# A change to a kernel

A Trainium2 kernel in Tile. Each change is traced through the code before it is run; then its result is given, and at the end why.

## The inputs

From the reference program:

~~~python
D_MODEL = 2048
BATCH = 1
SEQ = 512
DEPTH = 1
D_HGRN = D_MODEL // 2
HGRN_HEAD_DIM = 128
HGRN_HEADS = D_HGRN // HGRN_HEAD_DIM
D_POOL = D_MODEL - D_HGRN
POOL_WINDOWS = (2, 4, 8, 16)
POOL_GROUPS = len(POOL_WINDOWS)
POOL_GROUP_DIM = D_POOL // POOL_GROUPS
D_MIX = D_HGRN + D_POOL
D_IN = 4 * D_HGRN + D_POOL
D_FF = ((8 * D_MODEL // 3 + 255) // 256) * 256
CONV_WIDTH = 3
CHUNK = 64
N_MOD = 6
EPS = 1e-6
kernel_name = 'hymba_style_hgrn2_pool_hybrid'
_drawn_inputs = setup_inputs
def setup_inputs(seed: int = 0):
    key = jax.random.key(seed)
    ks = jax.random.split(key, 17)
    f32 = jnp.float32
    def nrm(k, shape, scale):
        return jax.random.normal(k, shape, f32) * scale
    def gain(k, shape):
        return 1.0 + 0.02 * jax.random.normal(k, shape, f32)
    return {
        'x': nrm(ks[0], (BATCH, SEQ, D_MODEL), 1.0),
        'c': nrm(ks[1], (BATCH, D_MODEL), 1.0),
        'ada_w': nrm(ks[2], (DEPTH, D_MODEL, N_MOD * D_MODEL), 0.5 * D_MODEL ** -0.5),
        'ada_b': nrm(ks[3], (DEPTH, N_MOD * D_MODEL), 0.01),
        'mix_norm_g': gain(ks[4], (DEPTH, D_MODEL)),
        'w_in': nrm(ks[5], (DEPTH, D_MODEL, D_IN), D_MODEL ** -0.5),
        'hgrn_lower_bounds': nrm(ks[6], (DEPTH, D_HGRN), 0.1),
        'hgrn_norm_g': gain(ks[7], (DEPTH, HGRN_HEAD_DIM)),
        'pool_w': nrm(ks[8], (DEPTH, POOL_GROUPS, POOL_GROUP_DIM, POOL_GROUP_DIM), POOL_GROUP_DIM ** -0.5),
        'pool_scale': gain(ks[9], (DEPTH, D_POOL)),
        'w_out': nrm(ks[10], (DEPTH, D_MIX, D_MODEL), D_MIX ** -0.5),
        'ffn_norm_g': gain(ks[11], (DEPTH, D_MODEL)),
        'w_up': nrm(ks[12], (DEPTH, D_MODEL, 2 * D_FF), D_MODEL ** -0.5),
        'conv_w': nrm(ks[13], (DEPTH, CONV_WIDTH, D_FF), CONV_WIDTH ** -0.5),
        'conv_b': nrm(ks[14], (DEPTH, D_FF), 0.01),
        'w_down': nrm(ks[15], (DEPTH, D_FF, D_MODEL), D_FF ** -0.5),
        'final_norm_g': gain(ks[16], (D_MODEL,)),
    }
def setup_inputs(seed=0):
    import zlib
    import numpy as np
    out = dict(_drawn_inputs(seed))
    spreads = {}
    factors = {'ada_b': 4.686,
     'mix_norm_g': 8.0,
     'hgrn_norm_g': 28.116,
     'pool_scale': 24.282,
     'ffn_norm_g': 23.299,
     'conv_b': 64.0,
     'final_norm_g': 8.374}
    for name, (base, spread) in spreads.items():
        noise = np.random.default_rng([zlib.crc32(name.encode()), seed]).standard_normal(out[name].shape)
        drawn = base * np.exp(spread * noise) if base else spread * noise
        out[name] = jnp.asarray(drawn.astype(out[name].dtype))
    for name, factor in factors.items():
        out[name] = (out[name] * factor).astype(out[name].dtype)
    return out
~~~

## The kernel

This version passes the check below. Lines that stand in the diff are not repeated here, as marked.

~~~python
# ... lines 1 to 4 stand in the diff
from concourse._compat import with_exitstack
F32 = mybir.dt.float32
F32R = mybir.dt.float32r
U8 = mybir.dt.uint8
AF = mybir.ActivationFunctionType
ALU = mybir.AluOpType
P = 128
T = 512
KT = 16
# ... lines 14 to 42 stand in the diff
        return ph.tile([P, T], F32, tag="sm", name="sm")
    cs = cp.tile([P, C_N], F32, name="cs")
    nc.sync.dma_start(cs, cst)
    mk = cp.tile([P, len(MASKED) * 256], U8, name="mk")
    ident = cs[:, C_ID:C_ID + P]
    eps = cp.tile([P, 1], F32, name="eps")
    V.memset(eps, EPS)
    ones_m = cp.tile([P, P], F32, name="ones_m")
    V.memset(ones_m, 1.0 / (P * KT))
    ones_h = cp.tile([P, P], F32, name="ones_h")
    V.memset(ones_h, 1.0 / (P * P))
    ca = [rp.tile([P, U], F32, tag="raw", name="ca") for _ in range(2)]
    for i in range(2):
# ... lines 56 to 77 stand in the diff
    V.tensor_tensor(lp, lp, lr, op=ALU.mult)
    V.tensor_tensor(lbt, lp, lp, op=ALU.subtract)
# ... lines 80 to 116 stand in the diff
        E.matmul(o, wL, mH, start=False, stop=stop)
    def rstd_of(ps):
        r = tt()
        A.activation(r, ps, AF.Ln, bias=eps)
        A.activation(r, r, AF.Exp, scale=-0.5)
        return r
    def split(src, pool=False):
        h = hp.tile([P, T], F32R, tag="hh", name="hh")
        l = hp.tile([P, T], F32R, tag="hl", name="hl")
# ... lines 126 to 418 stand in the diff
    for k in range(KT):
        t = tt()
# ... lines 421 to 463 stand in the diff
    for f in range(KT):
        (G if f % 3 == 2 else V).tensor_tensor(x1[f], x1[f], rb, op=ALU.mult)
        nc.sync.dma_start(out[f], x1[f])
def _layout(inputs):
    import numpy as np
    def ac(a):
        return np.ascontiguousarray(a)
    def cols(v):
        return v.reshape(-1, P).T
    x = ac(inputs["x"][0].T).reshape(KT, P, T)
    ada = ac(inputs["ada_w"][0].T).reshape(96, P, KT * P)
    def std(w):
        k, f = w.shape
        w = w.reshape(2, k // 2 // P, P, f // P, P).transpose(3, 0, 2, 1, 4)
        return ac(w).reshape(2 * (f // P), P, U)
    w = inputs["w_in"][0]
    seg = [w[:, i * 1024:(i + 1) * 1024] for i in range(5)]
    qf = np.stack([seg[0].reshape(2048, NH, P), seg[1].reshape(2048, NH, P)], axis=2)
# ... lines 482 to 488 stand in the diff
    w_up = std(np.stack([inputs["w_up"][0][:, :NJ * P].reshape(2048, NJ, P),
                         inputs["w_up"][0][:, NJ * P:].reshape(2048, NJ, P)], axis=2).reshape(2048, 2 * NJ * P))
    w_down = ac(inputs["w_down"][0].reshape(NJ, P, KT, P).transpose(2, 1, 0, 3)).reshape(KT, P, NJ * P)
    cw = inputs["conv_w"][0]
    t = np.arange(16)
    cst = np.concatenate([
        cols(inputs["mix_norm_g"][0]), cols(inputs["ada_b"][0]), cols(inputs["ffn_norm_g"][0]),
        cols(inputs["final_norm_g"]), cols(inputs["hgrn_lower_bounds"][0]), cols(inputs["hgrn_norm_g"][0]),
        cols(inputs["pool_scale"][0]), cols(cw[0]), cols(cw[1]), cols(cw[2]), cols(inputs["conv_b"][0]),
        np.eye(P, dtype=np.float32), np.broadcast_to((1.0 / (t + 1)).astype(np.float32), (P, 16)),
    ], axis=1)
    s = np.arange(P)[:, None]
    ms = []
    for h in MASKED:
        j = np.arange(64)[None, :]
# ... lines 504 to 510 stand in the diff
    import concourse.tile as _tile
    from concourse import mybir as _mybir
    from concourse.bass_utils import run_bass_kernel_spmd as _run
    nc = _bacc.Bacc("TRN2", target_bir_lowering=False, num_devices=1)
    arrays, args = {}, []
    for i, a in enumerate(_layout({k: _np.asarray(v) for k, v in inputs.items()})):
        arrays[f"in_{i}_dram"] = a
        args.append(nc.dram_tensor(f"in_{i}_dram", a.shape, _mybir.dt.from_np(a.dtype), kind="ExternalInput").ap())
    args.append(nc.dram_tensor("out_0_dram", (KT, P, T), F32, kind="ExternalOutput").ap())
    with _tile.TileContext(nc) as tc:
        trunk_kernel(tc, *args)
    r = _run(nc, [arrays], core_ids=[0])
    o = _np.asarray(r.results[0]["out_0_dram"])
    return _np.ascontiguousarray(o.reshape(KT * P, T).T).reshape(1, T, KT * P)
~~~

## The check

Each version is built for the chip and then run in the instruction-level simulator with its race detector on. The run must end, and the outputs must be finite and agree with the reference within bounds. A version can fail by a data race, a semaphore race, a deadlock, NaN or inf, wrong values, a read of memory that it has not written, or a refusal by the build. The simulator fills memory that was never written with NaN and refuses most reads of bytes that still belong to an earlier tile. Tile gives a tile its slot at its first write; tiles of one tag take their slots in the order in which the code first writes them, while other ready work may be reordered; a deadlock over slots is found when the kernel is built.

## Change 1, to the kernel above

~~~diff
--- before.py
+++ after.py
@@ -1,4 +1,5 @@
 from contextlib import ExitStack
+from functools import partial
 import concourse.bass as bass
 import concourse.tile as tile
 from concourse import mybir
@@ -14,29 +15,32 @@
 NH = 8
 NCH = T // P
 NJ = 44
-JCH = (9, 9, 9, 9, 8)
+JCH = (8, 8, 8, 8, 8, 4)
 TW = T + 16
 EPS = 1e-6
 LEVELS = (1, 2, 4, 8, 16, 32, 64)
 MASKED = (1, 2, 4, 8, 16)
 U = 1024
+BORD = [0, 1, 2, 3, 8, 9, 10, 11, 4, 5, 12, 13, 6, 7, 14, 15]
 C_G1, C_AB, C_G2, C_FG = 0, 16, 112, 128
 C_LB, C_NG, C_PS, C_CW, C_CB = 144, 152, 153, 161, 293
 C_ID, C_IC, C_N = 337, 465, 481
 @with_exitstack
-def trunk_kernel(ctx: ExitStack, tc: tile.TileContext, x, c, ada, w_in, pool_w, w_out, w_up, w_down, cst, msk, out):
+def trunk_kernel(ctx: ExitStack, tc: tile.TileContext, x, c, ada, w_in, w_qft, pool_w, w_out, w_up, w_down, cst, msk, out):
     nc = tc.nc
     V, A, G, E = nc.vector, nc.scalar, nc.gpsimd, nc.tensor
     cp = ctx.enter_context(tc.tile_pool(name="cp", bufs=1))
     sp = ctx.enter_context(tc.tile_pool(name="sp", bufs=1))
-    tp = ctx.enter_context(tc.tile_pool(name="tp", bufs=39))
+    tp = ctx.enter_context(tc.tile_pool(name="tp", bufs=40))
     hp = ctx.enter_context(tc.tile_pool(name="hp", bufs=16))
-    rp = ctx.enter_context(tc.tile_pool(name="rp", bufs=8))
-    wp = ctx.enter_context(tc.tile_pool(name="wp", bufs=3))
-    pm = ctx.enter_context(tc.tile_pool(name="pm", bufs=5, space=bass.MemoryType.PSUM))
-    ph = ctx.enter_context(tc.tile_pool(name="ph", bufs=3, space=bass.MemoryType.PSUM))
+    rp = ctx.enter_context(tc.tile_pool(name="rp", bufs=6))
+    wp = ctx.enter_context(tc.tile_pool(name="wp", bufs=4))
+    pm = ctx.enter_context(tc.tile_pool(name="pm", bufs=4, space=bass.MemoryType.PSUM))
+    ph = ctx.enter_context(tc.tile_pool(name="ph", bufs=4, space=bass.MemoryType.PSUM))
     def tt(dt=F32, n=T):
         return tp.tile([P, TW], dt, tag="t", name="t")[:, :n]
+    def th():
+        return sp.tile([P, 256], F32, tag="th", bufs=6, name="th")
     def mm_ps():
         return pm.tile([P, T], F32, tag="mm", name="mm")
     def sm_ps():
@@ -56,22 +60,12 @@
         nc.sync.dma_start(ca[i], c[:, i * U:(i + 1) * U].partition_broadcast(P))
     for i in range(2):
         A.activation(ca[i], ca[i], AF.Silu)
-    xs = []
-    for k in range(KT):
-        t = tt()
-        nc.sync.dma_start(t, x[k])
-        xs.append(t)
-    mf = tt(n=len(MASKED) * 64)
-    nc.sync.dma_start(mf, msk)
-    for i in range(len(MASKED)):
-        V.tensor_copy(mk[:, i * 256:(i + 1) * 256].rearrange("p (n c) -> p n c", n=NCH),
-                      mf[:, i * 64:(i + 1) * 64].unsqueeze(1).broadcast_to([P, NCH, 64]))
     lbt = cp.tile([P, NH], F32, name="lbt")
     oml = cp.tile([P, NH], F32, name="oml")
     lp = cp.tile([P, NH], F32, name="lp")
     lr = cp.tile([P, NH], F32, name="lr")
     lraw = cs[:, C_LB:C_LB + NH]
-    A.preload_act_table_set("natural_log_exp_and_others")
+    tc.keep_in_program_order(A.preload_act_table_set("natural_log_exp_and_others"))
     V.tensor_tensor(lp, lraw, lraw, op=ALU.subtract)
     A.activation(lp, lp, AF.Exp)
     V.reciprocal(lr, lp)
@@ -80,37 +74,42 @@
     V.tensor_scalar(lbt, lbt, 0.0, 1.0, ALU.max, ALU.min)
     V.tensor_scalar(oml, lbt, -1.0, 1.0, ALU.mult, ALU.add)
     mods = [cp.tile([P, KT], F32, name=f"mod{i}") for i in range(6)]
-    def ada_tile(m, k):
+    def gemv(src, vec):
         a = sp.tile([P, 2], F32, tag="acc", bufs=4, name="acc")
         for i in range(2):
             r = rp.tile([P, U], F32, tag="raw", name="raw")
-            nc.sync.dma_start(r, ada[m * KT + k][:, i * U:(i + 1) * U])
-            V.scalar_tensor_tensor(out=r, in0=r, scalar=1.0, in1=ca[i], op0=ALU.mult, op1=ALU.mult,
+            nc.sync.dma_start(r, src[:, i * U:(i + 1) * U])
+            V.scalar_tensor_tensor(out=r, in0=r, scalar=1.0, in1=vec[i], op0=ALU.mult, op1=ALU.mult,
                                    accum_out=a[:, i:i + 1])
+        return a
+    def ada_tile(m, k):
+        a = gemv(ada[m * KT + k], ca)
         b = cs[:, C_AB + m * KT + k:C_AB + m * KT + k + 1]
         V.scalar_tensor_tensor(out=mods[m][:, k:k + 1], in0=a[:, 0:1], scalar=a[:, 1:2], in1=b,
                                op0=ALU.add, op1=ALU.add)
     class Stream:
-        def __init__(self, aps, ahead=4, prep=2):
-            self.aps, self.ahead, self.prep = aps, ahead, prep
-            self.raw, self.hl, self.nr, self.np = {}, {}, 0, 0
-        def get(self, i, pool_low=False):
-            while self.nr < len(self.aps) and self.nr <= i + self.ahead:
+        def __init__(self, aps, ahead, prep):
+            self.subs = [(i, h) for i, ap in enumerate(aps) for h in range(ap.shape[-1] // T)]
+            self.aps, self.ahead, self.prep, self.eng = aps, ahead, prep, V
+            self.raw, self.hl, self.nr, self.np, self.i = {}, {}, 0, 0, -1
+        def get(self):
+            self.i += 1
+            while self.nr < len(self.aps) and self.nr <= self.subs[min(self.i + self.prep, len(self.subs) - 1)][0] + self.ahead:
                 ap = self.aps[self.nr]
                 r = rp.tile([P, U], F32, tag="raw", name="raw")
                 nc.sync.dma_start(r[:, :ap.shape[-1]], ap)
                 self.raw[self.nr] = r
                 self.nr += 1
-            while self.np < len(self.aps) and self.np <= i + self.prep:
-                n = self.aps[self.np].shape[-1]
-                r = self.raw.pop(self.np)
-                h = wp.tile([P, U], F32R, tag="wh", name="wh")
-                l = wp.tile([P, U], F32R, tag="wl", name="wl")
-                A.copy(h[:, :n], r[:, :n])
-                (G if pool_low else V).tensor_tensor(l[:, :n], r[:, :n], h[:, :n].bitcast(F32), op=ALU.subtract)
+            while self.np < len(self.subs) and self.np <= self.i + self.prep:
+                n, hf = self.subs[self.np]
+                r = self.raw[n][:, hf * T:(hf + 1) * T]
+                h = wp.tile([P, T], F32R, tag="wh", name="wh")
+                l = wp.tile([P, T], F32R, tag="wl", name="wl")
+                A.copy(h, r)
+                self.eng.tensor_tensor(l, r, h.bitcast(F32), op=ALU.subtract)
                 self.hl[self.np] = (h, l)
                 self.np += 1
-            return self.hl.pop(i)
+            return self.hl.pop(self.i)
     def mm3(o, wH, wL, mH, mL, start, stop):
         E.matmul(o, wH, mH, start=start, stop=False)
         E.matmul(o, wH, mL, start=False, stop=False)
@@ -126,293 +125,428 @@
         A.copy(h, src)
         (G if pool else V).tensor_tensor(l, src, h.bitcast(F32), op=ALU.subtract)
         return h, l
-    ssq = sm_ps()
-    for k in range(KT):
-        s = tt()
-        A.activation(s, xs[k], AF.Square)
-        E.matmul(ssq, ones_m, s, start=k == 0, stop=k == KT - 1)
-    rb = rstd_of(ssq)
-    st1 = Stream([w_in[i] for i in range(80)], ahead=1, prep=0)
-    accs = [mm_ps() for _ in range(5)] + [sm_ps() for _ in range(3)]
-    hs = []
+    def sumsq(ssa, k, t, eng):
+        if k == 0:
+            A.activation(ssa, t, AF.Square)
+        else:
+            s = tt()
+            A.activation(s, t, AF.Square)
+            eng.tensor_tensor(ssa, ssa, s, op=ALU.add)
+    units = [w_in[i] for i in range(80)] + [w_out[2 * f + i] for i in range(2) for f in range(KT)]
+    j0, ups, downs = 0, [], []
+    for jc in JCH:
+        ups.append([w_up[i] for i in range(4 * j0, 4 * (j0 + jc))])
+        downs.append([w_down[f][:, j0 * P:(j0 + jc) * P] for f in range(KT)])
+        j0 += jc
+    units += ups[0]
+    for i in range(len(JCH)):
+        if i + 1 < len(JCH):
+            units += ups[i + 1][:4]
+        units += downs[i]
+        if i + 1 < len(JCH):
+            units += ups[i + 1][4:]
+    st = Stream(units, ahead=0, prep=2)
+    accs = [mm_ps() for _ in range(4)] + [sm_ps() for _ in range(4)]
+    xs, hs = [], []
+    ssa = tt()
     for k in range(KT):
         ada_tile(1, k)
+        xt = tt()
+        nc.sync.dma_start(xt, x[k])
         a1 = sp.tile([P, 1], F32, tag="a1", bufs=4, name="a1")
         V.scalar_tensor_tensor(out=a1, in0=mods[1][:, k:k + 1], scalar=1.0, in1=cs[:, C_G1 + k:C_G1 + k + 1],
                                op0=ALU.add, op1=ALU.mult)
-        ada_tile(0, k)
-        G.tensor_tensor(xs[k], xs[k], rb, op=ALU.mult)
-        A.activation(xs[k], xs[k], AF.Identity, scale=a1, bias=mods[0][:, k:k + 1])
-        hs.append(split(xs[k]))
-        wH, wL = st1.get(k, pool_low=True)
+        sumsq(ssa, k, xt, G)
+        A.activation(xt, xt, AF.Identity, scale=a1)
+        xs.append(xt)
+        hs.append(split(xt))
         for f in range(8):
-            sl = slice(f * P, (f + 1) * P)
+            if f % 4 == 0:
+                wH, wL = st.get()
+            sl = slice((f % 4) * P, (f % 4 + 1) * P)
             mm3(accs[f], wH[:, sl], wL[:, sl], hs[k][0], hs[k][1], k == 0, k == KT - 1)
-    del xs
-    st1.ahead, st1.prep = 4, 2
-    kb = rp.tile([P, U], F32, tag="raw", name="kb")
-    G.memset(kb, 0.0)
-    kbuf = [kb[:, :T], kb[:, T:]]
+    st.ahead, st.prep, st.eng = 1, 3, G
+    mf = tt(n=len(MASKED) * 64)
+    nc.sync.dma_start(mf, msk)
+    for i in range(len(MASKED)):
+        G.tensor_copy(mk[:, i * 256:(i + 1) * 256].rearrange("p (n c) -> p n c", n=NCH),
+                      mf[:, i * 64:(i + 1) * 64].unsqueeze(1).broadcast_to([P, NCH, 64]))
+    raw_z = {}
+    for f in range(8):
+        z = tt()
+        if f == 0:
+            A.copy(z, accs[0])
+            nps = mm_ps()
+            E.matmul(nps, ones_m, ssa, start=True, stop=True)
+            rb0 = rstd_of(nps)
+            V.tensor_tensor(z, z, rb0, op=ALU.mult)
+        else:
+            V.tensor_tensor(z, accs[f], rb0, op=ALU.mult)
+        raw_z[f] = z
+    del accs
+    kb = [cp.tile([P, T], F32, name=f"kb{i}") for i in range(4)]
+    for b in kb:
+        G.memset(b, 0.0)
     qs, ks, lfs, vs, ys = {}, {}, {}, {}, {}
-    def log_sig(ps):
+    biases = cp.tile([P, KT], F32, name="biases")
+    ngs = cp.tile([P, 1], F32, name="ngs")
+    V.tensor_scalar(ngs, cs[:, C_NG:C_NG + 1], float(P) ** -0.5, None, ALU.mult)
+    def log_sig(z):
         a = tt()
-        A.activation(a, ps, AF.Abs)
+        A.activation(a, z, AF.Abs)
         A.activation(a, a, AF.Exp, scale=-1.0)
         A.activation(a, a, AF.Ln, bias=1.0)
-        V.scalar_tensor_tensor(out=a, in0=ps, scalar=0.0, in1=a, op0=ALU.min, op1=ALU.subtract)
+        V.scalar_tensor_tensor(out=a, in0=z, scalar=0.0, in1=a, op0=ALU.min, op1=ALU.subtract)
         return a
-    def silu(ps):
-        a = log_sig(ps)
+    def silu(z):
+        a = log_sig(z)
         A.activation(a, a, AF.Exp)
-        V.tensor_tensor(a, a, ps, op=ALU.mult)
+        V.tensor_tensor(a, a, z, op=ALU.mult)
         return a
-    def fin_q(hd, ps):
-        qs[hd] = silu(ps)
-    def fin_f(hd, ps):
-        m = log_sig(ps)
+    def biased(f):
+        z = raw_z.pop(f)
+        if f < KT:
+            b = BORD.index(f)
+            V.tensor_scalar(z, z, biases[:, b:b + 1], None, ALU.add)
+        return z
+    def fin_q(hd):
+        qs[hd] = silu(biased(2 * hd + (hd >= 4) * 8))
+    def fin_f(hd):
+        z = biased(2 * hd + 1 + (hd >= 4) * 8)
+        m = log_sig(z)
         kk = tt()
-        V.tensor_tensor(kk, m, ps, op=ALU.subtract)
+        V.tensor_tensor(kk, m, z, op=ALU.subtract)
         A.activation(kk, kk, AF.Exp)
         V.tensor_scalar(kk, kk, oml[:, hd:hd + 1], None, ALU.mult)
-        b = tt()
-        A.activation(b, ps, AF.Exp, scale=-1.0)
-        A.activation(b, b, AF.Ln, scale=lbt[:, hd:hd + 1], bias=1.0)
-        V.tensor_tensor(m, m, b, op=ALU.add)
+        A.activation(z, z, AF.Exp, scale=-1.0)
+        A.activation(z, z, AF.Ln, scale=lbt[:, hd:hd + 1], bias=1.0)
+        V.tensor_tensor(m, m, z, op=ALU.add)
         ks[hd], lfs[hd] = kk, m
+    def chunks(t):
+        return t.rearrange("p (n t) -> p n t", n=NCH)
     def hgrn(hd):
+        while hd < 4 and nbias[0] <= BORD.index(2 * hd + 1):
+            yield False
+        fin_q(hd)
+        yield False
+        fin_f(hd)
+        yield False
         q, kk, c_ = qs.pop(hd), ks.pop(hd), lfs.pop(hd)
-        sc = tt()
-        d = sm_ps()
-        for n in range(NCH):
-            sl = slice(n * P, (n + 1) * P)
-            E.matmul(d[:, sl], kk[:, sl], q[:, sl], start=True, stop=True)
-        idb = ident.unsqueeze(1).broadcast_to([P, NCH, P])
-        V.tensor_tensor(sc.rearrange("p (n t) -> p n t", n=NCH), d.rearrange("p (n t) -> p n t", n=NCH), idb, op=ALU.mult)
-        yield
-        for li, h in enumerate(LEVELS):
+        f0 = (hd % 4) * P
+        X = {}
+        sls = [slice(n * P, (n + 1) * P) for n in range(NCH)]
+        def vw(t, h):
+            return t.rearrange("p (b u h) -> p b u h", u=2, h=h)
+        def cw(t, h):
+            return t[:, :256].rearrange("p (b h) -> p b h", h=h)
+        def diag_pe():
+            X["d"] = d = sm_ps()
+            for sl in sls:
+                E.matmul(d[:, sl], kk[:, sl], q[:, sl], start=True, stop=True)
+        def diag_cp():
+            X["sc"] = sc = tt()
+            V.tensor_tensor(chunks(sc), chunks(X.pop("d")), ident.unsqueeze(1).broadcast_to([P, NCH, P]), op=ALU.mult)
+        def lev_vec(li):
+            h = LEVELS[li]
             nb = T // (2 * h)
-            def vw(t):
-                return t.rearrange("p (b u h) -> p b u h", u=2, h=h)
-            def cw(t):
-                return t[:, :256].rearrange("p (b h) -> p b h", h=h)
-            cv, qv, kv = vw(c_), vw(q), vw(kk)
+            cv, qv, kv = vw(c_, h), vw(q, h), vw(kk, h)
             end = cv[:, :, 0, h - 1:h].broadcast_to([P, nb, h])
-            qe = tt()
-            A.activation(cw(qe), cv[:, :, 1, :], AF.Exp)
-            V.tensor_tensor(cw(qe), cw(qe), qv[:, :, 1, :], op=ALU.mult)
+            qe = th()
+            A.activation(cw(qe, h), cv[:, :, 1, :], AF.Exp)
             if h == 1:
                 kt_ = kk
             else:
-                kt_ = kbuf[li % 2]
-                ke = tt()
-                V.tensor_tensor(cw(ke), end, cv[:, :, 0, :], op=ALU.subtract)
-                A.activation(cw(ke), cw(ke), AF.Exp)
-                V.tensor_tensor(vw(kt_)[:, :, 0, :], cw(ke), kv[:, :, 0, :], op=ALU.mult)
+                kt_ = kb[li % 4]
+                ke = th()
+                V.tensor_tensor(cw(ke, h), end, cv[:, :, 0, :], op=ALU.subtract)
+                A.activation(cw(ke, h), cw(ke, h), AF.Exp)
             V.tensor_tensor(cv[:, :, 1, :], cv[:, :, 1, :], end, op=ALU.add)
-            s = sm_ps()
+            V.tensor_tensor(cw(qe, h), cw(qe, h), qv[:, :, 1, :], op=ALU.mult)
+            if h > 1:
+                V.tensor_tensor(vw(kt_, h)[:, :, 0, :], cw(ke, h), kv[:, :, 0, :], op=ALU.mult)
+            X["l", li] = (kt_, qe)
+        def lev_pe(li):
+            kt_, qe = X.pop(("l", li))
+            X["s", li] = s = sm_ps()
             for n in range(NCH):
-                E.matmul(s[:, n * 64:(n + 1) * 64], kt_[:, n * P:(n + 1) * P], qe[:, n * 64:(n + 1) * 64],
-                         start=True, stop=True)
+                E.matmul(s[:, n * 64:(n + 1) * 64], kt_[:, sls[n]], qe[:, n * 64:(n + 1) * 64], start=True, stop=True)
+        def lev_cp(li):
+            h = LEVELS[li]
+            s, sc = X.pop(("s", li)), X["sc"]
             if h in MASKED:
-                V.copy_predicated(vw(sc)[:, :, 1, :], cw(mk[:, li * 256:(li + 1) * 256]), cw(s))
+                V.copy_predicated(vw(sc, h)[:, :, 1, :], cw(mk[:, li * 256:(li + 1) * 256], h), cw(s, h))
             else:
                 w = 2 * h
                 for b in range(P // w):
                     src = s[b * w:b * w + h, :256].rearrange("p (n b h) -> p n b h", n=NCH, h=h)[:, :, b, :]
-                    dst = sc[b * w:b * w + h].rearrange("p (n t) -> p n t", n=NCH)[:, :, b * w + h:b * w + w]
-                    A.copy(dst, src)
-            yield
-        ce = c_.rearrange("p (n t) -> p n t", n=NCH)
-        el = sp.tile([P, NCH], F32, tag="el", bufs=2, name="el")
-        A.activation(el, ce[:, :, P - 1], AF.Exp)
-        kd = tt()
-        V.tensor_tensor(kd.rearrange("p (n t) -> p n t", n=NCH), ce[:, :, P - 1:P].broadcast_to([P, NCH, P]), ce,
-                        op=ALU.subtract)
-        A.activation(kd, kd, AF.Exp)
-        V.tensor_tensor(kd, kd, kk, op=ALU.mult)
-        A.activation(c_, c_, AF.Exp)
-        V.tensor_tensor(q, q, c_, op=ALU.mult)
-        yield
-        kp = sm_ps()
-        for n in range(NCH - 1):
-            E.transpose(kp[:, n * P:(n + 1) * P], kd[:, n * P:(n + 1) * P], ident)
-        kT = tt()
-        A.copy(kT[:, :3 * P], kp[:, :3 * P])
-        v = vs[hd // 4]
-        f0 = (hd % 4) * P
-        dS = sm_ps()
-        S = tt()
-        for n in range(NCH - 1):
-            sl = slice(n * P, (n + 1) * P)
-            E.matmul(dS[:, sl], kT[:, sl], v[n][:, f0:f0 + P], start=True, stop=True)
-            if n == 0:
-                A.copy(S[:, sl], dS[:, sl])
-            else:
-                V.scalar_tensor_tensor(out=S[:, sl], in0=S[:, (n - 1) * P:n * P], scalar=el[:, n:n + 1], in1=dS[:, sl],
+                    A.copy(chunks(sc[b * w:b * w + h])[:, :, b * w + h:b * w + w], src)
+        def fin_vec():
+            ce = chunks(c_)
+            X["el"] = el = sp.tile([P, NCH], F32, tag="el", bufs=4, name="el")
+            A.activation(el, ce[:, :, P - 1], AF.Exp)
+            X["kd"] = kd = tt()
+            V.tensor_tensor(chunks(kd), ce[:, :, P - 1:P].broadcast_to([P, NCH, P]), ce, op=ALU.subtract)
+            A.activation(kd, kd, AF.Exp)
+            V.tensor_tensor(kd, kd, kk, op=ALU.mult)
+            A.activation(c_, c_, AF.Exp)
+            V.tensor_tensor(q, q, c_, op=ALU.mult)
+        def kt_pe():
+            kd = X.pop("kd")
+            X["kp"] = kp = sm_ps()
+            for n in range(NCH - 1):
+                E.transpose(kp[:, sls[n]], kd[:, sls[n]], ident)
+        def kt_cp():
+            X["kT"] = kT = tt()
+            A.copy(kT[:, :3 * P], X.pop("kp")[:, :3 * P])
+        def s_pe():
+            kT, v = X.pop("kT"), vs[hd // 4]
+            X["dS"] = dS = sm_ps()
+            for n in range(NCH - 1):
+                E.matmul(dS[:, sls[n]], kT[:, sls[n]], v[n][:, f0:f0 + P], start=True, stop=True)
+        def s_cp():
+            dS, el = X.pop("dS"), X.pop("el")
+            X["S"] = S = tt()
+            A.copy(S[:, sls[0]], dS[:, sls[0]])
+            for n in range(1, NCH - 1):
+                V.scalar_tensor_tensor(out=S[:, sls[n]], in0=S[:, sls[n - 1]], scalar=el[:, n:n + 1], in1=dS[:, sls[n]],
                                        op0=ALU.mult, op1=ALU.add)
-        yield
-        o = sm_ps()
-        for n in range(NCH):
-            sl = slice(n * P, (n + 1) * P)
-            E.matmul(o[:, sl], v[n][:, f0:f0 + P], sc[:, sl], start=True, stop=n == 0)
-            if n:
-                E.matmul(o[:, sl], S[:, (n - 1) * P:n * P], q[:, sl], start=False, stop=True)
-        sq = tt()
-        A.activation(sq, o, AF.Square)
-        nrm = sm_ps()
-        E.matmul(nrm, ones_h, sq, start=True, stop=True)
-        r = rstd_of(nrm)
-        y = tt()
-        V.scalar_tensor_tensor(out=y, in0=o, scalar=ngs, in1=r, op0=ALU.mult, op1=ALU.mult)
-        ys[hd] = y
-        yield
-    ngs = cp.tile([P, 1], F32, name="ngs")
-    V.tensor_scalar(ngs, cs[:, C_NG:C_NG + 1], float(P) ** -0.5, None, ALU.mult)
-    def fin_g(hd, ps):
-        s = silu(ps)
-        return s
+        def o_pe():
+            S, sc, v = X.pop("S"), X.pop("sc"), vs[hd // 4]
+            X["o"] = o = sm_ps()
+            for n in range(NCH):
+                E.matmul(o[:, sls[n]], v[n][:, f0:f0 + P], sc[:, sls[n]], start=True, stop=n == 0)
+                if n:
+                    E.matmul(o[:, sls[n]], S[:, sls[n - 1]], q[:, sls[n]], start=False, stop=True)
+        def o_cp():
+            o = X.pop("o")
+            X["sq"] = sq = tt()
+            A.activation(sq, o, AF.Square)
+            X["y"] = y = tt()
+            A.activation(y, o, AF.Copy, scale=ngs)
+        def n_pe():
+            X["n"] = nrm = sm_ps()
+            E.matmul(nrm, ones_h, X.pop("sq"), start=True, stop=True)
+        def n_cp():
+            y = X.pop("y")
+            V.tensor_tensor(y, y, rstd_of(X.pop("n")), op=ALU.mult)
+            ys[hd] = y
+        def nop():
+            pass
+        stages = [(nop, diag_pe, diag_cp)]
+        stages += [(partial(lev_vec, i), partial(lev_pe, i), partial(lev_cp, i)) for i in range(len(LEVELS))]
+        stages += [(fin_vec, kt_pe, kt_cp)]
+        for a, b in ((s_pe, s_cp), (o_pe, o_cp), (n_pe, n_cp)):
+            stages += [(nop, nop, nop)] * 2 + [(nop, a, b)]
+        for i in range(len(stages) + 4):
+            while i == 2 + len(LEVELS) + 4 and hd // 4 not in vs:
+                yield True
+            if i >= 4:
+                stages[i - 4][2]()
+            if 2 <= i < len(stages) + 2:
+                stages[i - 2][1]()
+            if i < len(stages):
+                stages[i][0]()
+            yield i > len(LEVELS)
     pooled = {}
-    def fin_u(ui, ps):
+    def fin_u(ui):
         w = POOLW[ui // 2]
         b = tt(n=TW)
         G.memset(b[:, 0:16], 0.0)
-        A.copy(b[:, 16:], ps)
+        bb = BORD.index(8 + ui)
+        V.tensor_scalar(b[:, 16:], raw_z.pop(8 + ui), biases[:, bb:bb + 1], None, ALU.add)
         cur, sh = b, 1
         while sh < w:
             nx = tt(n=TW)
             lo = 2 * sh - 1
             V.tensor_tensor(nx[:, lo:], cur[:, lo:], cur[:, lo - sh:TW - sh], op=ALU.add)
             cur, sh = nx, 2 * sh
-        p = tt()
-        V.scalar_tensor_tensor(out=p, in0=cur[:, 16:], scalar=1.0 / w, in1=b[:, 16:], op0=ALU.mult, op1=ALU.subtract)
-        V.tensor_tensor(p[:, :w - 1], cur[:, 16:16 + w - 1], cs[:, C_IC:C_IC + w - 1], op=ALU.mult)
-        V.tensor_tensor(p[:, :w - 1], p[:, :w - 1], b[:, 16:16 + w - 1], op=ALU.subtract)
+            if sh == 4:
+                yield
+        p = cur[:, 16:]
+        hd_ = sp.tile([P, 16], F32, tag="uh", bufs=2, name="uh")
+        V.tensor_tensor(hd_[:, :w - 1], p[:, :w - 1], cs[:, C_IC:C_IC + w - 1], op=ALU.mult)
+        V.scalar_tensor_tensor(out=p, in0=p, scalar=1.0 / w, in1=b[:, 16:], op0=ALU.mult, op1=ALU.subtract)
+        V.tensor_tensor(p[:, :w - 1], hd_[:, :w - 1], b[:, 16:16 + w - 1], op=ALU.subtract)
         h, l = tt(F32R), tt(F32R)
         A.copy(h, p)
         V.tensor_tensor(l, p, h.bitcast(F32), op=ALU.subtract)
         pooled[ui] = (h, l)
+        yield
     POOLW = (2, 4, 8, 16)
-    def pool_mm(gi):
-        r = rp.tile([P, U], F32, tag="raw", name="raw")
-        nc.sync.dma_start(r[:, :512], pool_w[gi])
-        h, l = tt(F32R), tt(F32R)
-        A.copy(h, r[:, :512])
-        V.tensor_tensor(l, r[:, :512], h.bitcast(F32), op=ALU.subtract)
-        yield
-        for e in range(2):
-            o = mm_ps()
+    def pool_all():
+        for gi in range(4):
             for k in range(2):
-                sl = slice(k * 256 + e * P, k * 256 + (e + 1) * P)
-                mm3(o, h[:, sl], l[:, sl], *pooled[2 * gi + k], k == 0, k == 1)
-            y = tt()
-            i = 2 * gi + e
-            V.tensor_scalar(y, o, cs[:, C_PS + i:C_PS + i + 1], None, ALU.mult)
-            ys[NH + i] = y
-        yield
+                while nbias[0] <= BORD.index(8 + 2 * gi + k):
+                    yield
+                yield from fin_u(2 * gi + k)
+            r = rp.tile([P, U], F32, tag="raw", name="raw")
+            nc.sync.dma_start(r[:, :T], pool_w[gi])
+            h, l = tt(F32R), tt(F32R)
+            A.copy(h, r[:, :T])
+            V.tensor_tensor(l, r[:, :T], h.bitcast(F32), op=ALU.subtract)
+            yield
+            yield
+            os = []
+            for e in range(2):
+                o = mm_ps()
+                for k in range(2):
+                    sl = slice(k * 256 + e * P, k * 256 + (e + 1) * P)
+                    mm3(o, h[:, sl], l[:, sl], *pooled[2 * gi + k], k == 0, k == 1)
+                os.append(o)
+            yield
+            for e in range(2):
+                y = tt()
+                i = 2 * gi + e
+                A.activation(y, os[e], AF.Copy, scale=cs[:, C_PS + i:C_PS + i + 1])
+                ys[NH + i] = y
+            yield
     bg = []
+    nbias = [0]
     def pump(n=1):
         for _ in range(n):
-            while bg:
-                try:
-                    next(bg[0])
+            i = 0
+            while i < len(bg):
+                r = next(bg[i], None)
+                if r is None:
+                    bg.pop(i)
+                elif r:
+                    i += 1
+                else:
                     break
-                except StopIteration:
-                    bg.pop(0)
-    for f in range(8):
-        (fin_q if f % 2 == 0 else fin_f)(f // 2, accs[f])
-    del accs
-    adaq = [(2, k) for k in range(KT)] + [(4, k) for k in range(KT)] + [(3, k) for k in range(KT)] + [(5, k) for k in range(KT)]
+    pq = []
+    def pump_pool():
+        while pq:
+            try:
+                next(pq[0])
+                break
+            except StopIteration:
+                pq.pop(0)
+    def bias_all():
+        sb = []
+        for i in range(2):
+            r = rp.tile([P, U], F32, tag="raw", name="sb")
+            for hf in range(2):
+                ps = sm_ps()
+                for k in range(4):
+                    m = mods[0][:, i * 8 + hf * 4 + k:i * 8 + hf * 4 + k + 1]
+                    E.matmul(ps[:, k * P:(k + 1) * P], m.broadcast_to([P, P]), ident, start=True, stop=True)
+                A.copy(r[:, hf * T:(hf + 1) * T], ps)
+            sb.append(r)
+        yield
+        for f in range(KT):
+            a = gemv(w_qft[f], sb)
+            V.tensor_tensor(biases[:, f:f + 1], a[:, 0:1], a[:, 1:2], op=ALU.add)
+            nbias[0] += 1
+            yield
+    def std_tile(srcs, o, side=None):
+        n = len(srcs)
+        for k in range(n):
+            if k % 4 == 0:
+                wH, wL = st.get()
+            sl = slice((k % 4) * P, (k % 4 + 1) * P)
+            mm3(o, wH[:, sl], wL[:, sl], srcs[k][0], srcs[k][1], k == 0, k == n - 1)
+            if side is not None and k % 4 == 3:
+                side()
+    for k in range(KT):
+        G.tensor_tensor(xs[k], xs[k], rb0, op=ALU.mult)
+    adaq = [(0, k) for k in range(KT)]
+    def mk_side(pumps=0.0, adas=0.0, bgs=0.0, pools=0.0):
+        acc = [0.0, 0.0, 0.0, 0.0]
+        def f():
+            for i, (r, fn) in enumerate(((pumps, pump), (adas, ada_next), (bgs, lambda: next(bgen, None)), (pools, pump_pool))):
+                acc[i] += r
+                while acc[i] >= 1:
+                    acc[i] -= 1
+                    fn()
+        return f
     def ada_next():
         if adaq:
             ada_tile(*adaq.pop(0))
-    un = 16
-    def std_tile(st, un, srcs, o, npu):
-        nk = 0
-        for u in range(2):
-            wH, wL = st.get(un + u)
-            for j in range(npu[u]):
-                sl = slice(j * P, (j + 1) * P)
-                mm3(o, wH[:, sl], wL[:, sl], srcs[nk][0], srcs[nk][1], nk == 0, nk == len(srcs) - 1)
-                nk += 1
-    def proj_i(g):
-        nonlocal un
-        o = [mm_ps() for _ in range(NCH)]
-        for u in range(8):
-            wH, wL = st1.get(un)
-            un += 1
-            for kk in range(2):
-                k = 2 * u + kk
-                sl = slice(kk * 512, (kk + 1) * 512)
-                for n in range(NCH):
-                    ts = slice(n * P, (n + 1) * P)
-                    hH, hL = hs[k]
-                    E.matmul(o[n], hH[:, ts], wH[:, sl], start=k == 0, stop=False)
-                    E.matmul(o[n], hH[:, ts], wL[:, sl], start=False, stop=False)
-                    E.matmul(o[n], hL[:, ts], wH[:, sl], start=False, stop=k == KT - 1)
-            pump()
-            if u % 4 == 3:
-                ada_next()
+    sd = mk_side(adas=0.5)
+    for f in range(8, 16):
+        o = mm_ps()
+        std_tile(hs, o, side=sd)
+        z = tt()
+        V.tensor_tensor(z, o, rb0, op=ALU.mult)
+        raw_z[f] = z
+    hs = []
+    for k in range(KT):
+        A.activation(xs[k], xs[k], AF.Identity, bias=mods[0][:, k:k + 1])
+        hs.append(split(xs[k]))
+    del xs
+    adaq += [(m, k) for m in (2, 4, 3, 5) for k in range(KT)]
+    bgen = bias_all()
+    next(bgen)
+    def proj_i(g, side):
+        o = [mm_ps() for _ in range(3)] + [sm_ps()]
+        for k in range(KT):
+            wH, wL = st.get()
+            hH, hL = hs[k]
+            for n in range(NCH):
+                ts = slice(n * P, (n + 1) * P)
+                E.matmul(o[n], hH[:, ts], wH, start=k == 0, stop=False)
+                E.matmul(o[n], hH[:, ts], wL, start=False, stop=False)
+                E.matmul(o[n], hL[:, ts], wH, start=False, stop=k == KT - 1)
+            side()
         vs[g] = []
         for n in range(NCH):
             t = tt()
             A.copy(t, o[n])
             vs[g].append(t)
-    def proj(fin, i):
-        nonlocal un
+    bg += [hgrn(hd) for hd in range(4)]
+    proj_i(0, mk_side(pumps=0.5, bgs=0.5))
+    pq += [pool_all()]
+    sd = mk_side(pumps=0.75, adas=0.25, bgs=0.5, pools=0.5)
+    for f in range(8, 16):
         o = mm_ps()
-        std_tile(st1, un, hs, o, (8, 8))
-        un += 2
-        r = fin(i, o)
-        pump(3)
-        ada_next()
-        return r
-    proj_i(0)
-    for hd in range(4):
-        bg.append(hgrn(hd))
-    for hd in range(4, 8):
-        proj(fin_q, hd)
-        proj(fin_f, hd)
-    proj_i(1)
-    for hd in range(4, 8):
-        bg.append(hgrn(hd))
-    for ui in range(8):
-        proj(fin_u, ui)
-        if ui % 2 == 1:
-            bg.insert(0, pool_mm(ui // 2))
+        std_tile(hs, o, side=sd)
+        z = tt()
+        A.copy(z, o)
+        raw_z[f + 8] = z
+        if f % 2:
+            bg.append(hgrn(f // 2))
+    proj_i(1, mk_side(pumps=0.75, adas=0.5, pools=0.5))
+    gs = []
+    sd = mk_side(pumps=1, adas=0.5, pools=0.5)
     for hd in range(8):
-        s = proj(fin_g, hd)
-        while hd not in ys:
-            pump()
-        V.tensor_tensor(ys[hd], ys[hd], s, op=ALU.mult)
-    while bg:
-        pump()
-    hs = [None] * KT
-    korder = list(range(NH, KT)) + list(range(NH))
-    hs = [split(ys.pop(k)) for k in korder]
-    st2 = Stream([w_out[i] for i in range(32)])
+        o = mm_ps()
+        std_tile(hs, o, side=sd)
+        gs.append(silu(o))
+    while pq:
+        pump_pool()
     x1 = []
-    ssa = tt()
-    def sumsq(k, t):
-        if k == 0:
-            A.activation(ssa, t, AF.Square)
-        else:
-            s = tt()
-            A.activation(s, t, AF.Square)
-            V.tensor_tensor(ssa, ssa, s, op=ALU.add)
+    hs = [split(ys.pop(k)) for k in range(NH, 2 * NH)]
+    sd = mk_side(pumps=1, adas=0.25)
+    def gate_y():
+        for hd in range(8):
+            if hd in ys and gs[hd] is not None:
+                V.tensor_tensor(ys[hd], ys[hd], gs[hd], op=ALU.mult)
+                gs[hd] = None
     for f in range(KT):
         xr = tt()
         nc.sync.dma_start(xr, x[f])
         o = mm_ps()
-        std_tile(st2, 2 * f, hs, o, (8, 8))
+        std_tile(hs, o, side=sd)
         V.scalar_tensor_tensor(out=xr, in0=o, scalar=mods[2][:, f:f + 1], in1=xr, op0=ALU.mult, op1=ALU.add)
         x1.append(xr)
-        sumsq(f, xr)
+        gate_y()
+    while bg:
+        pump()
+        gate_y()
+    hs = [split(ys.pop(k)) for k in range(NH)]
+    sd = mk_side(adas=0.5)
+    ssa = tt()
+    for f in range(KT):
+        o = mm_ps()
+        std_tile(hs, o, side=sd)
+        V.scalar_tensor_tensor(out=x1[f], in0=o, scalar=mods[2][:, f:f + 1], in1=x1[f], op0=ALU.mult, op1=ALU.add)
+        sumsq(ssa, f, x1[f], G)
+    while len(adaq) > KT:
         ada_next()
-        ada_next()
+    st.eng = V
     ps = sm_ps()
     E.matmul(ps, ones_m, ssa, start=True, stop=True)
     rb = rstd_of(ps)
-    st3 = Stream([w_up[i] for i in range(4 * NJ)])
     a2 = cp.tile([P, KT], F32, name="a2")
     V.scalar_tensor_tensor(out=a2, in0=mods[4], scalar=1.0, in1=cs[:, C_G2:C_G2 + KT], op0=ALU.add, op1=ALU.mult)
     hs = []
@@ -421,43 +555,42 @@
         V.scalar_tensor_tensor(out=t, in0=x1[k], scalar=a2[:, k:k + 1], in1=rb, op0=ALU.mult, op1=ALU.mult)
         A.activation(t, t, AF.Identity, bias=mods[3][:, k:k + 1])
         hs.append(split(t))
-    wd, j0 = [], 0
-    for jc in JCH:
-        hb = (jc + 1) // 2
-        for f in range(KT):
-            wd += [w_down[f][:, j0 * P:(j0 + hb) * P], w_down[f][:, (j0 + hb) * P:(j0 + jc) * P]]
-        j0 += jc
-    st4 = Stream(wd)
-    un3 = un4 = 0
-    j = -1
-    for cch, jc in enumerate(JCH):
-        acts = []
-        for _ in range(jc):
+    ssa = tt()
+    def up_tile(j):
+        oa, ov = mm_ps(), mm_ps()
+        std_tile(hs, oa)
+        std_tile(hs, ov)
+        t = tt()
+        w0, w1, w2 = (cs[:, C_CW + i * NJ + j:C_CW + i * NJ + j + 1] for i in range(3))
+        A.activation(t, oa, AF.Identity, scale=w2, bias=cs[:, C_CB + j:C_CB + j + 1])
+        V.scalar_tensor_tensor(out=t[:, 1:], in0=oa[:, :T - 1], scalar=w1, in1=t[:, 1:], op0=ALU.mult, op1=ALU.add)
+        V.scalar_tensor_tensor(out=t[:, 2:], in0=oa[:, :T - 2], scalar=w0, in1=t[:, 2:], op0=ALU.mult, op1=ALU.add)
+        A.activation(t, t, AF.Silu)
+        V.tensor_tensor(t, t, ov, op=ALU.mult)
+        h, l = tt(F32R), tt(F32R)
+        A.copy(h, t)
+        V.tensor_tensor(l, t, h.bitcast(F32), op=ALU.subtract)
+        ada_next()
+        return h, l
+    acts, j = [], 0
+    last = len(JCH) - 1
+    for i, jc in enumerate(JCH):
+        while len(acts) < jc:
+            acts.append(up_tile(j))
             j += 1
-            oa, ov = mm_ps(), mm_ps()
-            std_tile(st3, un3, hs, oa, (8, 8))
-            std_tile(st3, un3 + 2, hs, ov, (8, 8))
-            un3 += 4
-            t = tt()
-            w0, w1, w2 = (cs[:, C_CW + i * NJ + j:C_CW + i * NJ + j + 1] for i in range(3))
-            A.activation(t, oa, AF.Identity, scale=w2, bias=cs[:, C_CB + j:C_CB + j + 1])
-            V.scalar_tensor_tensor(out=t[:, 1:], in0=oa[:, :T - 1], scalar=w1, in1=t[:, 1:], op0=ALU.mult, op1=ALU.add)
-            V.scalar_tensor_tensor(out=t[:, 2:], in0=oa[:, :T - 2], scalar=w0, in1=t[:, 2:], op0=ALU.mult, op1=ALU.add)
-            A.activation(t, t, AF.Silu)
-            V.tensor_tensor(t, t, ov, op=ALU.mult)
-            h, l = tt(F32R), tt(F32R)
-            A.copy(h, t)
-            V.tensor_tensor(l, t, h.bitcast(F32), op=ALU.subtract)
-            acts.append((h, l))
-            ada_next()
+        nxt = []
+        if i < last:
+            nxt.append(up_tile(j))
+            j += 1
         for f in range(KT):
             o = mm_ps()
-            std_tile(st4, un4, acts, o, ((jc + 1) // 2, jc // 2))
-            un4 += 2
+            std_tile(acts, o)
             V.scalar_tensor_tensor(out=x1[f], in0=o, scalar=mods[5][:, f:f + 1], in1=x1[f], op0=ALU.mult, op1=ALU.add)
-            if cch == len(JCH) - 1:
-                sumsq(f, x1[f])
+            if i == last:
+                sumsq(ssa, f, x1[f], V)
                 A.activation(x1[f], x1[f], AF.Copy, scale=cs[:, C_FG + f:C_FG + f + 1])
+        acts = nxt
+    tc.keep_in_program_order(A.preload_act_table_set("natural_log_exp_and_others"))
     ps = sm_ps()
     E.matmul(ps, ones_m, ssa, start=True, stop=True)
     rb = rstd_of(ps)
@@ -482,7 +615,10 @@
     first = qf[:, :4].reshape(KT, P, U)
     second = std(qf[:, 4:].reshape(2048, U))
     wi = ac(seg[2].reshape(8, 2, P, 2, 512).transpose(3, 0, 2, 1, 4)).reshape(16, P, U)
-    w_in = np.concatenate([first, wi[:8], second, wi[8:], std(seg[4]), std(seg[3])], axis=0)
+    u = seg[4]
+    w_in = np.concatenate([first, std(u), wi[:8], second, wi[8:], std(seg[3])], axis=0)
+    qfu = np.concatenate([qf[:, :4].reshape(2048, 8, P), u.reshape(2048, 8, P)], axis=1)[:, BORD]
+    w_qft = ac(qfu.transpose(1, 2, 0))
     pool_w = ac(inputs["pool_w"][0].reshape(4, 2, P, 256).transpose(0, 2, 1, 3)).reshape(4, P, 512)
     wo = inputs["w_out"][0]
     w_out = std(np.concatenate([wo[1024:], wo[:1024]], axis=0))
@@ -504,7 +640,7 @@
         tpos = (j // h) * 2 * h + h + j % h
         ms.append(((s // (2 * h) == tpos // (2 * h)) & (s % (2 * h) < h)).astype(np.float32))
     msk = np.concatenate(ms, axis=1)
-    return [x, ac(inputs["c"]), ada, ac(w_in), pool_w, w_out, w_up, w_down, ac(cst), ac(msk)]
+    return [x, ac(inputs["c"]), ada, ac(w_in), w_qft, pool_w, w_out, w_up, w_down, ac(cst), ac(msk)]
 def kernel(**inputs):
     import numpy as _np
     import concourse.bacc as _bacc
~~~

### Trace

1. Hunks in order.
   - Constants: `JCH` becomes (8,8,8,8,8,4), `BORD` is new, `w_qft` is a new input.
   - Pools: tp 40, rp 6, wp 4, pm 4, ph 4, new tag `th` with 6.
   - The x and mask loads move; `preload_act_table_set` is wrapped.
   - `gemv` is split out; `Stream` hands out 512-column halves.
   - Sum of squares, first projections and `raw_z` are reordered; `rb0` and `biases` are applied after the matmul.
   - `kb` becomes four cp tiles; `hgrn` becomes 18 three-part stages; pooling and `pump` are rewritten and `mk_side` is new.
   - w_out runs in two passes over `x1`; one up tile runs ahead of each down group but the last; the `_layout` order changes.

2. Space, bytes per partition.
   - tp 40·2112=84480; hp 32·2048=65536; rp 6·4096=24576; wp 8·2048=16384.
   - sp: 6·1024 plus about 512 of small tags = 6656.
   - cp: cs 1924 (1952 padded), mk 1280, ones 1024, mods 384, kb 8192, small tiles about 320, = 13152.
   - Total 210784. The Trainium skill gives about 208 KiB usable on trn2, so about 2000 bytes remain. PSUM is 4+4=8 banks. It fits.

3. Does the single stream match the layout? w_in has 16+16+8+16+8+16=80 units of two halves. The k loop calls `get` at f=0 and f=4: 32 halves, 16 units. Eight `std_tile` calls of four gets take 16 units, `std(u)`. `proj_i(0)` takes 16 halves, `wi[:8]`, half kk holding k=2u+kk. Then second 16, `wi[8:]` 8, gate 16. w_out order is i outer, f inner, and each `std_tile` with n=8 takes one unit. FFN: `ups[0]`, then one up tile (4 units), downs, the remaining ups; the loop consumes the same. The last group has 512 columns, one half, n=4. All agree.

4. Algebra. `sumsq` reads `xt` before the scale. accs hold W·(x·a1); z = acc·rb0, and the bias is W·mod0. In `bias_all`, lhsT has every column equal to m and rhs is the identity, so out[i,j]=m[j]: the row broadcast needed. `w_qft` is (16,128,2048) in BORD order, and `BORD.index(f)` picks the column. Heads 4 to 7 use keys 16 to 23 from `hs`, which already holds the shift, so f<KT rightly skips the bias.

5. Are mods written before they are read? mods[0]: 8 tiles · 4 sides · 0.5 = 16 `ada_next`, all before the Identity bias. Of the next 64: 8 in the second projection, 8 in `proj_i(1)`, 16 with the gates, so mods[2] and mods[4] exist before w_out. The two w_out passes add 8 and 16, making 56, past mods[3]. The last 8 come with the first 8 up tiles, before mods[5] is read. `biases`: `hgrn(0)` waits for nbias>1, `hgrn(2)` for >9, and `pool_all` waits per ui. Each read follows its write.

6. hgrn stages. At i, cp of i-4, pe of i-2 and vec of i are emitted. `diag_cp` makes sc at i=4 and level 0 copies at i=5. kT is written at 12 and read at 13; S at 15 and read at 16; the last level copy is at 11, o_pe at 16; n_pe at 19, n_cp at 21, the last trip of range(22). `fin_vec` changes q at i=8, after the diagonal (2) and the last qe (7). The first head stops at i=13 until `vs` has its key, and `vs[g]` is filled without a pump.

7. Could stale halves of `kb` leak? The u=1 half keeps an older level. Those columns become rows of s for u=1 keys. The mask or `s[b * w:b * w + h]` leaves those rows out, and `G.memset` made the bytes finite. No leak.

8. PSUM. A head holds at most 2 sm banks through the levels and 1 afterwards; the next head starts 10 pumps later, so at most 3 are live. `[sm_ps()]` in `proj_i` makes 4 of 4. At the start accs fill all 8 banks; `A.copy(z, accs[0])` is that bank's last access, so `nps` can take it.

9. tp. Before the second split: xs 16, raw_z 16, rb0 1 = 33. After `proj_i(1)` (44 pumps): ys 2, three heads about 9, raw_z 6 for heads, vs 8, pooling about 9 = 34, plus temporaries. Gate end: gs 8, ys 6+8, vs 4, two heads 6 = 32. FFN: x1 16, acts 16, ahead pair 2, t 1 = 35. Below 40.

10. rp is the tight one. During `proj_i(0)`, ca holds 2 and sb holds 2. After `get` with i=65: unit 34 is half converted and unit 35 is loaded, 2 more, 6 of 6. The side at k=1 then asks for a raw tile in `gemv`. Deadlock? The freeing work is later in the code: i=66 converts sub 69, the second half of unit 34. It needs wh/wl slots, freed by the matmuls of sub 65, which precede the side. It needs no raw, tt or biases value. It is therefore ready work of another tag and may pass the blocked DMA. Then gemv gets unit 34's slot, uses and frees it, and unit 36 follows. The same pattern holds at odd i in the second projection, where ada, bias and `pool_w` tiles take turns in that one slot.

11. That cycle check extends to PSUM: sub i's output bank and everything ahead of it in its tag stand earlier in the code than the blocked gemv, so there is no wait cycle. After `bias_all` ends, two slots return.

12. Operands. GpSimd touches only SBUF: ssa, xs, mk, wl, kb. `AF.Copy` with a [P,1] scale already occurs on `x1`. Each `scalar_tensor_tensor` has at most one PSUM tensor. `uh` holds 16, w-1 is at most 15, and the pooled head is saved in it before `p` is overwritten. `keep_in_program_order` is not shown in the printed lines; its name only fixes an order that the code's own sequence satisfies.

13. Weighing. No fault was found. The riskiest new access is gemv's raw tile with six of six slots held; `A.copy(h, r)` with the subtraction of the next `get` closes it. Space and the wrapper's behaviour are lesser risks. The forecast is a pass.

Verdict before the run: it passes the check (chance of passing: 82 in 100).

### Result

The version passed the check.

## Why change 1 passed

A near version read memory that it had not written, or went out of bounds:

~~~text
RuntimeError: Attempt to read data for sbuf tensor biases_1030 (id: 250) accessed memory that's uninitialized
~~~

From that version to this one:

~~~diff
--- before.py
+++ after.py
@@ -226,4 +226,6 @@
         return t.rearrange("p (n t) -> p n t", n=NCH)
     def hgrn(hd):
+        while hd < 4 and nbias[0] <= BORD.index(2 * hd + 1):
+            yield False
         fin_q(hd)
         yield False
@@ -375,4 +377,6 @@
         for gi in range(4):
             for k in range(2):
+                while nbias[0] <= BORD.index(8 + 2 * gi + k):
+                    yield
                 yield from fin_u(2 * gi + k)
             r = rp.tile([P, U], F32, tag="raw", name="raw")
@@ -398,4 +402,5 @@
             yield
     bg = []
+    nbias = [0]
     def pump(n=1):
         for _ in range(n):
@@ -432,4 +437,5 @@
             a = gemv(w_qft[f], sb)
             V.tensor_tensor(biases[:, f:f + 1], a[:, 0:1], a[:, 1:2], op=ALU.add)
+            nbias[0] += 1
             yield
     def std_tile(srcs, o, side=None):
~~~

The change adds the shift projection late. `z` is first scaled by `rb0`, and `biased` then adds a column of `biases`. Those columns are produced one per `next(bgen, None)`, interleaved with the head generators.

In `proj_i(0, mk_side(pumps=0.5, bgs=0.5))` both rates first reach 1 at the second side call. The tuple there lists `pump` before the bias step, so head 0 is pumped while `nbias[0]` is 0. The guard `while hd < 4 and nbias[0] <= BORD.index(2 * hd + 1)` yields there, and again at the fourth side call with one column written. `fin_q(0)` runs at the sixth, with two columns written. Head 2 needs `BORD.index(5)`, which is 9, so ten columns. Pooling has its own loop on `BORD.index(8 + 2 * gi + k)`.

The near version lacks both loops and the counter. Its first pump emits the read of column 0 in code before any write to it. Tile orders conflicting accesses as the code emits them, so no semaphore can repair this. The message names `biases` as uninitialized. The read in `fin_q(0)` is the likely one, since the message gives no instruction. The rule comes from the check: memory never written may as a rule not be read.

On a chip. No chip run of this version is shown, and a pass in the simulator leaves that open.

The trace in hindsight. The forecast was right. Step 5 decided it: it found that each `biases` read follows its write through the waits in `hgrn` and `pool_all`, which are the lines the near version lacks. It gave the thresholds but did not run the side calls. Those show that the pump comes before the bias step and that the guard really yields twice.

No step misleads the forecast, but two are inexact. Step 6 says that the first head stops at i=13 until `vs` has its key. The eight pumps of `proj_i(0)` bring head 0 only to i=3 before `vs[0]` is filled, so it never stops there. Step 12's list of GpSimd operands leaves out the memset of `b` in `fin_u` and the last multiply on `x1`, which are also in SBUF. The recount agrees on 210784 bytes, 80 w_in units, 56 ada tiles, 44 pumps, 22 trips and six raw tiles held at i=65.

Step 12 rested on the name of `keep_in_program_order`, whose definition is not printed. Step 9 used rounded live counts. The pass settles the doubts about space, slot deadlock and that wrapper for the build and simulator only.

To carry over. When generators that read a table column by column are interleaved with the generator that fills it, run the first side calls by hand in tuple order. Check that a guard compares the count written with the permuted index (`BORD.index`), not with the head number.
